# A change to a kernel

A Trainium2 kernel in Tile. Each change is traced through the code before it is run; then its result is given, and at the end why.

## The inputs

From the reference program:

~~~python
D_MODEL = 1024
BATCH = 1
SEQ = 1024
DEPTH = 1
DEC_BATCH = 1
DEC_SEQ = 32
PAST_LEN = 512
CHUNK = 64
D_MIX = D_MODEL
D_CONV = D_MIX // 2
D_RET = D_MIX - D_CONV
N_RET_HEADS = 4
HEAD_DIM = D_RET // N_RET_HEADS
CONV_WIDTH = 31
D_FF = 2816
ROPE_THETA = 10000.0
EPS = 1e-6
D_IN = 2 * D_CONV + 4 * D_RET
kernel_name = "hybrid_conformer_retention_stream_step"
_first_inputs = setup_inputs
_narrow_inputs = setup_inputs
~~~

The reference program's inputs, by name, type and shape:

~~~text
x_prompt: float32 [1, 1024, 1024]
x_sample: float32 [1, 32, 1024]
state_conv: float32 [1, 1, 30, 512]
state_ret: float32 [1, 1, 4, 128, 128]
ffn1_norm_pre: float32 [1, 1024]
ffn1_w_gate: float32 [1, 1024, 2816]
ffn1_w_up: float32 [1, 1024, 2816]
ffn1_w_down: float32 [1, 2816, 1024]
ffn1_norm_post: float32 [1, 1024]
mix_norm_pre: float32 [1, 1024]
w_in: float32 [1, 1024, 3072]
conv_w: float32 [1, 31, 512]
conv_b: float32 [1, 512]
conv_ln_g: float32 [1, 512]
conv_ln_b: float32 [1, 512]
ret_gn_g: float32 [1, 512]
w_out: float32 [1, 1024, 1024]
mix_norm_post: float32 [1, 1024]
ffn2_norm_pre: float32 [1, 1024]
ffn2_w_gate: float32 [1, 1024, 2816]
ffn2_w_up: float32 [1, 1024, 2816]
ffn2_w_down: float32 [1, 2816, 1024]
ffn2_norm_post: float32 [1, 1024]
~~~

## The kernel

This version passes the check below.

~~~python
import heapq
from contextlib import ExitStack
import numpy as np
import concourse.bass as bass
import concourse.tile as tile
from concourse import mybir
from concourse._compat import with_exitstack
F32 = mybir.dt.float32
F32R = mybir.dt.float32r
AF = mybir.ActivationFunctionType
ALU = mybir.AluOpType
P = 128
D = 1024
KD = D // P
FF = 2816
NF = FF // P
TS = 32
TP = 1024
T = TS + TP
PAST = 512
CH = [(0, 416), (416, 384), (800, 256)]
RCH = [[(0, TS), (32, P), (160, P), (288, P)], [(0, P), (128, P), (256, P)], [(0, P), (128, P)]]
GAP = 30
LCH = [(0, 446), (446, 384), (830, 256)]
LGR = [[(0, P), (128, P), (256, P), (384, 62)], RCH[1], RCH[2]]
NCV = 4
CW = 31
H = 4
EPS = 1e-6
GAMMA = [1.0 - 2.0 ** (-5 - h) for h in range(H)]
VEC = {}
_o = 0
for _n, _w in (("f1pre", 8), ("f1post", 8), ("mpre", 8), ("mpost", 8), ("f2pre", 8), ("f2post", 8),
               ("cw", NCV * CW), ("cb", NCV), ("lg", NCV), ("lb", NCV), ("gn", H), ("zc", H), ("ex", H)):
    VEC[_n] = _o
    _o += _w
NVEC = _o
TB = 4
NWL = 7
TAP = 1.5
RT = (3.0, 8.0, 1.0, 4.0)
PN = (11.0, 12.0, 9.0)
GROUPS = [[0, 1], [2, 3], [4, 5, 6], [7, 8, 9], [10, 11, 12], [13, 14, 15], [16, 17, 18], [19, 20, 21]]
@with_exitstack
def layer_kernel(ctx: ExitStack, tc: tile.TileContext, a: dict, o: dict):
    nc = tc.nc
    PS = bass.MemoryType.PSUM
    cst = ctx.enter_context(tc.tile_pool(name="cst", bufs=1))
    wsp = ctx.enter_context(tc.tile_pool(name="wsp", bufs=6))
    raw = ctx.enter_context(tc.tile_pool(name="raw", bufs=2))
    yp = ctx.enter_context(tc.tile_pool(name="yp", bufs=1))
    act = ctx.enter_context(tc.tile_pool(name="act", bufs=17))
    tmp = ctx.enter_context(tc.tile_pool(name="tmp", bufs=2))
    sml = ctx.enter_context(tc.tile_pool(name="sml", bufs=2))
    psm = ctx.enter_context(tc.tile_pool(name="psm", bufs=4, space=PS))
    pss = ctx.enter_context(tc.tile_pool(name="pss", bufs=2, space=PS))
    drm = ctx.enter_context(tc.tile_pool(name="drm", bufs=1, space=bass.MemoryType.DRAM))
    vec = cst.tile([P, NVEC], F32, name="vec")
    idn = cst.tile([P, P], F32, name="idn")
    idh = cst.tile([P, P], F32, name="idh")
    one = cst.tile([P, P], F32, name="one")
    mhalf = cst.tile([P, 4], F32, name="mhalf")
    on512 = cst.tile([P, P], F32, name="on512")
    rcol = [cst.tile([P, 4], F32, name=f"rcol{c}") for c in range(len(CH))]
    rbc = [cst.tile([P, n], F32, name=f"rbc{c}") for c, (_, n) in enumerate(CH)]
    uid = [0]
    def nm(s):
        uid[0] += 1
        return f"{s}_{uid[0]}"
    now = [0.0]
    pend = []
    def later(dt, fn):
        uid[0] += 1
        heapq.heappush(pend, (now[0] + dt, uid[0], fn))
    def advance(dt):
        now[0] += dt
        while pend and pend[0][0] <= now[0]:
            heapq.heappop(pend)[2]()
    def step():
        t, _, fn = heapq.heappop(pend)
        now[0] = max(now[0], t)
        fn()
    def flush():
        while pend:
            step()
    ready = [False] * len(CH)
    waiting = [[] for _ in CH]
    def scaled(c, fn):
        if ready[c]:
            fn()
        else:
            waiting[c].append(fn)
    def col(name, i):
        return vec[:, VEC[name] + i:VEC[name] + i + 1]
    def weight(src, eng=None, pieces=1):
        r = raw.tile([P, KD, P], F32, name=nm("raw"), tag="raw")
        hi = wsp.tile([P, KD, P], F32R, name=nm("whi"), tag="wh")
        lo = wsp.tile([P, KD, P], F32R, name=nm("wlo"), tag="wl")
        s, m = src.rearrange("p (k c) -> p k c", k=KD), KD // pieces
        def piece(i):
            e = slice(i * m, (i + 1) * m)
            nc.sync.dma_start(out=r[:, e], in_=s[:, e])
            nc.scalar.activation(hi[:, e], r[:, e], AF.Copy)
            (eng or nc.gpsimd).tensor_tensor(lo[:, e], r[:, e], hi[:, e], ALU.subtract)
        if pieces > 1:
            return (hi, lo), piece
        piece(0)
        return hi, lo
    def xtile(c, dt, s):
        return act.tile([P, CH[c][1]], dt, name=nm(s), tag=f"x{c}")
    def ttile(n, s, tag="t"):
        return tmp.tile([P, LCH[0][1]], F32, name=nm(s), tag=tag, bufs=TB if tag == "t" else 1 if tag == "dg" else 2)[:, :n]
    def gemm(ps, wx, start=True, stop=True):
        last = len(wx) - 1
        n = ps.shape[1]
        for i, ((wh, wl), (xh, xl)) in enumerate(wx):
            nc.tensor.matmul(ps, wh, xh, start=start and i == 0, stop=False)
            nc.tensor.matmul(ps, wh, xl, start=False, stop=False)
            nc.tensor.matmul(ps, wl, xh, start=False, stop=stop and i == last)
            advance(3 * (n / 2400 + 0.0025))
    def ytile(c, k, s):
        return yp.tile([P, CH[c][1]], F32, name=nm(s), tag=f"y{c}_{k}")
    def proj(c, w, xn, s):
        while len(xn[c]) < KD or None in xn[c]:
            step()
        p = mmt(CH[c][1], s)
        gemm(p, [((w[0][:, k], w[1][:, k]), xn[c][k]) for k in range(KD)])
        return p
    def mmt(n, s):
        return psm.tile([P, 512], F32, name=nm(s), tag="mm")[:, :n]
    def stt(n, s, tag="st"):
        return pss.tile([P, 512], F32, name=nm(s), tag=tag)[:, :n]
    def norm(ss, n, groups, inv, ident, done, rpre=None, rout=None, dt=(1.0, 2.5)):
        def first():
            m = len(groups)
            sp = stt(4, "sp")
            for j, (r0, w) in enumerate(groups):
                e = min(r0 + P, n)
                nc.tensor.matmul(sp[:e - r0, j:j + 1], ss[:, r0:e], one[:, 0:1], start=True, stop=True)
            full = [(P, 0, m)] if min(w for _, w in groups[-1:]) == P else [(P, 0, m - 1), (groups[-1][1], m - 1, m)]
            v = sml.tile([P, 4], F32, name=nm("v"), tag="v")
            r = rout if rout is not None else sml.tile([P, 4], F32, name=nm("r"), tag="r")
            for w, j0, j1 in full:
                vv, ss_, rr = v[:w, j0:j1], sp[:w, j0:j1], r[:w, j0:j1]
                if rpre is not None:
                    rp = rpre[:w, j0:j1]
                    t = sml.tile([P, 4], F32, name=nm("v2"), tag="v2")[:w, j0:j1]
                    nc.vector.tensor_tensor(t, ss_, rp, ALU.mult)
                    nc.vector.tensor_tensor(t, t, rp, ALU.mult)
                    ss_ = t
                nc.vector.tensor_scalar(vv, ss_, inv, EPS, ALU.mult, ALU.add)
                nc.gpsimd.tensor_tensor(rr, vv, mhalf[:w, j0:j1], ALU.pow)
                if rpre is not None:
                    nc.vector.tensor_tensor(rr, rr, rp, ALU.mult)
            dg = ttile(n, "dg", "dg")
            runs = []
            for j, (r0, w) in enumerate(groups):
                if runs and runs[-1][2] == w:
                    runs[-1][3] += 1
                else:
                    runs.append([j, r0, w, 1])
            for j, r0, w, k in runs:
                nc.vector.tensor_tensor(
                    dg[:w, r0:r0 + k * w].rearrange("p (j i) -> p j i", j=k),
                    ident[:w, None, :w].to_broadcast([w, k, w]),
                    r[:w, j:j + k, None].to_broadcast([w, k, w]),
                    ALU.mult,
                )
            def second():
                bc = stt(n, "bc", "op")
                for _, r0, w, k in runs:
                    nc.tensor.matmul(bc[:, r0:r0 + k * w], one[:w, :], dg[:w, r0:r0 + k * w], start=True, stop=True)
                done(bc)
            later(dt[1], second)
        later(dt[0], first)
    def square(s, t, n, pool=False):
        q = ttile(n, "ss", "ss") if s is None else ttile(n, "sq")
        if pool:
            nc.gpsimd.tensor_tensor(q, t, t, ALU.mult)
        else:
            nc.scalar.activation(q, t, AF.Square)
        if s is None:
            s = q
        else:
            nc.vector.tensor_tensor(s, s, q, ALU.add)
        return s
    def split_x(c, xs, g, k):
        hi = xtile(c, F32R, "xh")
        lo = xtile(c, F32R, "xl")
        nc.scalar.activation(hi, xs, AF.Copy, scale=col(g, k))
        nc.vector.scalar_tensor_tensor(lo, xs, col(g, k), hi, ALU.mult, ALU.subtract)
        return hi, lo
    def pre_norm(c, ss, dt=(1.0, 2.5)):
        n = CH[c][1]
        ready[c] = False
        def done(bc):
            nc.scalar.activation(rbc[c], bc, AF.Copy)
            ready[c] = True
            while waiting[c]:
                waiting[c].pop(0)()
        norm(ss, n, RCH[c], 1.0 / D, idn, done, rout=rcol[c], dt=dt)
    def load_x(c, src, ks=range(KD), new=None):
        o0, n = CH[c]
        xs = []
        for k in ks:
            t = new(c, k, "x") if new else xtile(c, F32, "x")
            nc.sync.dma_start(out=t, in_=src[k, :, o0:o0 + n])
            xs.append(t)
        return xs
    def post_norm(c, ss, ys, xs, g, half, dst, gpre, rpre, nxt):
        o0, n = CH[c]
        ready[c] = False
        def done(bc):
            s2 = None
            for k in range(KD):
                nc.vector.scalar_tensor_tensor(ys[k], ys[k], col(g, k), bc, ALU.mult, ALU.mult)
                (nc.vector if gpre is None and k % 2 else nc.gpsimd).tensor_tensor(xs[k], xs[k], ys[k], ALU.add)
                nc.sync.dma_start(out=dst[k, :, o0:o0 + n], in_=xs[k])
                if gpre:
                    nxt[c].append(split_x(c, xs[k], gpre, k))
                    s2 = square(s2, xs[k], n)
            if gpre:
                pre_norm(c, s2, (PN[c], 2.5))
        norm(ss, n, RCH[c], 1.0 / D, idh if half else idn, done, rpre=rpre)
    def glu_unit(c, wg, wu, xn, ffp, out, interleave=False):
        n = CH[c][1]
        if interleave:
            pg, pu = mmt(n, "pg"), mmt(n, "pu")
            for k in range(KD):
                for ps, w in ((pg, wg), (pu, wu)):
                    gemm(ps, [((w[0][:, k], w[1][:, k]), xn[c][k])], k == 0, k == KD - 1)
        else:
            pg = proj(c, wg, xn, "pg")
            pu = proj(c, wu, xn, "pu")
        def finish():
            tg = ttile(n, "tg", "sg")
            nc.vector.tensor_tensor(tg, pg, rbc[c], ALU.mult)
            sg = ttile(n, "sg")
            nc.scalar.activation(sg, tg, AF.Silu)
            h32 = ttile(n, "h32")
            nc.vector.tensor_tensor(h32, sg, pu, ALU.mult)
            hi = ffp.tile([P, n], F32R, name=nm("hh"), tag=f"hh{c}")
            lo = ffp.tile([P, n], F32R, name=nm("hl"), tag=f"hl{c}")
            nc.scalar.activation(hi, h32, AF.Copy)
            nc.vector.tensor_tensor(lo, h32, hi, ALU.subtract)
            out[c] = (hi, lo)
        scaled(c, finish)
    def ffn(xn, wgu, wdn, res, gpost, dst, gpre, ffp, ws=None, order=(0, 1, 2)):
        ys = [[None] * KD for _ in CH]
        nxt = [[] for _ in CH]
        for gi, grp in enumerate(GROUPS):
            hs = {}
            runs = [grp[:2]] + [[f] for f in grp[2:]] if gi == 0 else [[f] for f in grp]
            for run in runs:
                ws = ws or [(weight(wgu[f, 0]), weight(wgu[f, 1])) for f in run]
                for c in order:
                    for f, (wg, wu) in zip(run, ws):
                        glu_unit(c, wg, wu, xn, ffp, hs.setdefault(f, {}), c == order[0] and f == run[0] and order[0] != 0)
                ws, order = None, range(len(CH))
            wd = [weight(wdn[f]) for f in grp]
            last = gi == len(GROUPS) - 1
            if last:
                xs = [load_x(c, res) for c in range(len(CH))]
            for c, (o0, n) in enumerate(CH):
                ss = None
                for k in range(KD):
                    pd = mmt(n, "pd")
                    gemm(pd, [((w[0][:, k], w[1][:, k]), hs[f][c]) for f, w in zip(grp, wd)])
                    if gi == 0:
                        ys[c][k] = ytile(c, k, "y")
                        nc.scalar.activation(ys[c][k], pd, AF.Copy)
                    else:
                        nc.vector.tensor_tensor(ys[c][k], ys[c][k], pd, ALU.add)
                    if last:
                        ss = square(ss, ys[c][k], n)
                if last:
                    post_norm(c, ss, ys[c], xs[c], gpost, True, dst, gpre, rcol[c], nxt)
        return nxt
    def mixer(xn, mx):
        W = CW - 1 + TS + CW - 1 + TP
        msk = mx.tile([P, P], F32, name="msk")
        nc.sync.dma_start(out=msk, in_=a["msk"])
        cos, sin = [], []
        for c, (o0, n) in enumerate(CH):
            for lst, k, x in ((cos, 4, "cos"), (sin, 5, "sin")):
                t = ytile(c, k, x)
                nc.sync.dma_start(out=t, in_=a[x][:, o0:o0 + n])
                lst.append(t)
        rv = mx.tile([P, len(CH), 4, H], F32, name="rv")
        ut = []
        for i in range(NCV):
            u = mx.tile([P, W], F32, name=nm("u"), tag="uc", bufs=5)
            nc.sync.dma_start(out=u[:, 0:CW - 1], in_=a["sconv"][:, i, :])
            nc.gpsimd.memset(u[:, CW - 1 + TS:2 * (CW - 1) + TS], 0.0)
            ut.append(u)
        def glu(c, i, pb, pa):
            o0, n = CH[c]
            tb = ttile(n, "tb", "sg")
            nc.vector.tensor_tensor(tb, pb, rbc[c], ALU.mult)
            sg = ttile(n, "sgm")
            nc.scalar.activation(sg, tb, AF.Sigmoid)
            ta = ttile(n, "ta")
            nc.vector.tensor_tensor(ta, pa, rbc[c], ALU.mult)
            u = ut[i]
            if c == 0:
                nc.gpsimd.tensor_tensor(u[:, CW - 1:CW - 1 + TS], sg[:, :TS], ta[:, :TS], ALU.mult)
                nc.gpsimd.tensor_tensor(u[:, 2 * (CW - 1) + TS:2 * (CW - 1) + n], sg[:, TS:], ta[:, TS:], ALU.mult)
            else:
                nc.gpsimd.tensor_tensor(u[:, 2 * (CW - 1) + o0:2 * (CW - 1) + o0 + n], sg, ta, ALU.mult)
        for i0 in (0, 2):
            pair = [(i, weight(a["wb"][i]), weight(a["wa"][i])) for i in (i0, i0 + 1)]
            for c, (o0, n) in enumerate(CH):
                for i, wb, wa in pair:
                    pb = proj(c, wb, xn, "pb")
                    pa = proj(c, wa, xn, "pa")
                    scaled(c, lambda c=c, i=i, pb=pb, pa=pa: glu(c, i, pb, pa))
            if i0 == 0:
                for c, (o0, n) in enumerate(CH):
                    nc.gpsimd.tensor_tensor(cos[c], cos[c], rbc[c], ALU.mult)
                    nc.gpsimd.tensor_tensor(sin[c], sin[c], rbc[c], ALU.mult)
                    for j, (_, L) in enumerate(RCH[c]):
                        nc.vector.tensor_scalar(rv[:L, c, j], vec[:L, VEC["zc"]:VEC["zc"] + H], rcol[c][:L, j:j + 1], None, ALU.mult)
        cv = []
        def conv():
            for i in range(NCV):
                u = ut[i]
                nc.sync.dma_start(out=o["convs"][:, i, :], in_=u[:, TS:TS + CW - 1])
                nc.sync.dma_start(out=o["convp"][:, i, :], in_=u[:, W - (CW - 1):])
                cc = mx.tile([P, W], F32, name=nm("cv"), tag="uc", bufs=5)[:, :W - (CW - 1)]
                w = VEC["cw"] + i * CW
                m = W - (CW - 1)
                nc.vector.tensor_scalar(cc, u[:, 0:m], vec[:, w:w + 1], col("cb", i), ALU.mult, ALU.add)
                yield
                for j in range(1, CW):
                    nc.vector.scalar_tensor_tensor(cc, u[:, j:j + m], vec[:, w + j:w + j + 1], cc, ALU.mult, ALU.add)
                    yield
                cv.append(cc)
        taps = conv()
        def tap():
            if next(taps, 0) is None:
                later(TAP, tap)
        tap()
        r32 = [[None] * len(CH) for _ in range(H)]
        S = {}
        cr = [[None] * KD for _ in CH]
        def retain(h, c, j, r0, L, t):
            smp = L == TS
            o0 = CH[c][0]
            q, k, v = (t[x][:, r0:r0 + L] for x in "qkv")
            def first():
                kp = stt(P, "kp")
                nc.tensor.transpose(kp[:L], k, idn)
                sp = stt(L, "spp")
                nc.tensor.matmul(sp[:L], k, q, start=True, stop=True)
                kt = sml.tile([P, P], F32, name=nm("kt"), tag="kt")
                nc.scalar.activation(kt[:L], kp[:L], AF.Copy, scale=float(GAMMA[h] ** L))
                vp = stt(P, "vp")
                nc.tensor.transpose(vp[:L], v, idn)
                vt = sml.tile([P, P], F32, name=nm("vt"), tag="vt")
                nc.scalar.activation(vt[:L], vp[:L], AF.Copy, scale=rv[:L, c, j, h:h + 1])
                sm = sml.tile([P, P], F32, name=nm("sm"), tag="sm")
                nc.vector.tensor_tensor(sm[:L, :L], sp[:L], msk[:L, :L], ALU.mult)
                later(RT[0], lambda: second(kt, vt, sm))
            def second(kt, vt, sm):
                if smp:
                    R = sml.tile([P, P], F32, name=nm("st0"), tag="st0", bufs=1)
                    nc.sync.dma_start(out=R, in_=a["sret"][:, h, :])
                else:
                    R = S.get(h)
                up = stt(P, "up")
                nc.tensor.matmul(up, kt[:L], vt[:L], start=True, stop=True)
                op = stt(P, "op", "op")
                nc.tensor.matmul(op[:L], sm[:L, :L], vt[:L], start=True, stop=R is None)
                if R is not None:
                    nc.tensor.matmul(op[:L], q, R, start=False, stop=True)
                Sn = sml.tile([P, P], F32, name=nm("S"), tag="S", bufs=3)
                if R is None:
                    nc.scalar.activation(Sn, up, AF.Copy)
                else:
                    nc.vector.scalar_tensor_tensor(Sn, R, float(GAMMA[h] ** L), up, ALU.mult, ALU.add)
                if smp:
                    nc.sync.dma_start(out=o["rets"][:, h, :], in_=Sn)
                else:
                    S[h] = Sn
                    if o0 + r0 + L == T:
                        nc.sync.dma_start(out=o["retp"][:, h, :], in_=Sn)
                bs = sml.tile([P, 6], F32, name=nm("bs"), tag="bs")
                mv = sml.tile([P, 2], F32, name=nm("mv"), tag="mv")
                nc.vector.bn_stats(bs[:L], op[:L])
                nc.vector.bn_aggr(mv[:L], bs[:L])
                rs = sml.tile([P, 2], F32, name=nm("rs"), tag="rs")
                nc.vector.tensor_scalar(rs[:L, 0:1], mv[:L, 1:2], vec[:L, VEC["ex"] + h:VEC["ex"] + h + 1], None, ALU.add)
                nc.gpsimd.tensor_tensor(rs[:L, 1:2], rs[:L, 0:1], mhalf[:L, 0:1], ALU.pow)
                on = sml.tile([P, P], F32, name=nm("on"), tag="on")
                nc.vector.tensor_scalar(on[:L], op[:L], mv[:L, 0:1], rs[:L, 1:2], ALU.subtract, ALU.mult)
                later(RT[1], lambda: third(on))
            def third(on):
                rp = stt(L, "rp")
                nc.tensor.transpose(rp, on[:L], idn[:L, :L])
                if r32[h][c] is None:
                    r32[h][c] = ytile(c, h, "r32")
                r = r32[h][c][:, r0:r0 + L]
                nc.vector.scalar_tensor_tensor(r, rp, col("gn", h), t["g"][:, r0:r0 + L], ALU.mult, ALU.mult)
                if j == len(RCH[c]) - 1 and h == H - 1:
                    for hh in range(H):
                        n = CH[c][1]
                        hi = xtile(c, F32R, "rh")
                        lo = xtile(c, F32R, "rl")
                        nc.scalar.activation(hi, r32[hh][c], AF.Copy)
                        nc.vector.tensor_tensor(lo, r32[hh][c], hi, ALU.subtract)
                        cr[c][NCV + hh] = (hi, lo)
            later(RT[2] + RT[3] * j, first)
        def conv_norm(c):
            l0, n = LCH[c]
            cs = [cv[i][:, l0:l0 + n] for i in range(NCV)]
            s = ttile(n, "cs", "ss")
            nc.gpsimd.tensor_tensor(s, cs[0], cs[1], ALU.add)
            nc.gpsimd.tensor_tensor(s, s, cs[2], ALU.add)
            nc.gpsimd.tensor_tensor(s, s, cs[3], ALU.add)
            def mean():
                mb = stt(n, "mb", "op")
                nc.tensor.matmul(mb, on512, s, start=True, stop=True)
                s2 = None
                for i in range(NCV):
                    nc.vector.tensor_tensor(cs[i], cs[i], mb, ALU.subtract)
                    s2 = square(s2, cs[i], n)
                norm(s2, n, LGR[c], 1.0 / (NCV * P), idn, scale)
            def scale(bc):
                for i in range(NCV):
                    cn = ttile(n, "cn")
                    nc.vector.tensor_tensor(cn, cs[i], bc, ALU.mult)
                    nc.scalar.activation(cn, cn, AF.Silu, scale=col("lg", i), bias=col("lb", i))
                    hi = xtile(c, F32R, "ch")
                    lo = xtile(c, F32R, "cl")
                    for d0, s0, m in ([(0, 0, TS), (TS, TS + GAP, n - TS - GAP)] if c == 0 else [(0, 0, n)]):
                        nc.scalar.activation(hi[:, d0:d0 + m], cn[:, s0:s0 + m], AF.Copy)
                        nc.vector.tensor_tensor(lo[:, d0:d0 + m], cn[:, s0:s0 + m], hi[:, d0:d0 + m], ALU.subtract)
                    cr[c][i] = (hi, lo)
            later(2.5, mean)
        for h in range(H):
            w = {x: weight(a["w" + x][h]) for x in "qkvg"}
            for c, (o0, n) in enumerate(CH):
                ts_ = {}
                for x in "qkvg":
                    p = proj(c, w[x], xn, "p" + x)
                    t = mx.tile([P, CH[0][1]], F32, name=nm(x), tag=x, bufs=2)[:, :n] if x in "qk" else ytile(c, 6 if x == "v" else 7, x)
                    if x in "qk":
                        sw = ttile(n, "sw")
                        nc.scalar.activation(sw[0:64], p[64:128], AF.Copy)
                        nc.scalar.activation(sw[64:128], p[0:64], AF.Copy)
                        nc.vector.tensor_tensor(t, p, cos[c], ALU.mult)
                        nc.gpsimd.tensor_tensor(sw, sw, sin[c], ALU.mult)
                        nc.gpsimd.tensor_tensor(t, t, sw, ALU.add)
                    elif x == "v":
                        nc.scalar.activation(t, p, AF.Copy)
                    else:
                        nc.vector.tensor_tensor(t, p, rbc[c], ALU.mult)
                        nc.scalar.activation(t, t, AF.Silu)
                    ts_[x] = t
                for j, (r0, L) in enumerate(RCH[c]):
                    retain(h, c, j, r0, L, ts_)
                if h == H - 1:
                    for _ in taps:
                        pass
                    conv_norm(c)
        return cr
    def out_proj(cr, res, gpost, dst, gpre):
        nxt = [[] for _ in CH]
        xs = {}
        ys = [[] for _ in CH]
        for cs in ((0, 1), (2,)):
            ss = {c: None for c in cs}
            for k0 in range(0, KD, 2):
                ws = [weight(a["wo"][k]) for k in (k0, k0 + 1)]
                for c in cs:
                    n = CH[c][1]
                    for k, w in enumerate(ws, k0):
                        p = proj(c, w, cr, "po")
                        y = ytile(c, k, "y")
                        nc.scalar.activation(y, p, AF.Copy)
                        ys[c].append(y)
                        ss[c] = square(ss[c], y, n)
            for c in cs:
                xs[c] = load_x(c, res)
                post_norm(c, ss[c], ys[c], xs[c], gpost, False, dst, gpre, None, nxt)
        return nxt
    x1 = drm.tile([KD, P, T], F32, name="x1")
    x2 = drm.tile([KD, P, T], F32, name="x2")
    with tc.manual_schedule(engines={mybir.EngineType.PE}):
        nc.sync.dma_start(out=vec, in_=a["vec"])
        nc.vector.memset(one, 1.0)
        nc.vector.memset(mhalf, -0.5)
        nc.vector.memset(on512, 1.0 / (NCV * P))
        xn = [None] * len(CH)
        first = [weight(a["wgu1"][0, 0], pieces=2), weight(a["wgu1"][0, 1], nc.vector, 2)]
        c = 2
        xs, xn[c] = [], []
        for i in range(2):
            for _, piece in first:
                piece(i)
            ks = range(i * KD // 2, (i + 1) * KD // 2)
            xs += load_x(c, a["x"], ks, ytile)
            xn[c] += [split_x(c, xs[k], "f1pre", k) for k in ks]
        nc.sync.dma_start(out=idn, in_=a["idn"])
        nc.vector.tensor_scalar(idh, idn, 0.5, None, ALU.mult)
        ws = [tuple(w for w, _ in first), (weight(a["wgu1"][1, 0], nc.vector), weight(a["wgu1"][1, 1]))]
        def stat(c, xs, dt):
            ss = None
            for k in range(KD):
                ss = square(ss, xs[k], CH[c][1])
            pre_norm(c, ss, dt)
        later(3.0, lambda x=xs: stat(2, x, (3.5, 2.0)))
        for c, dt in ((0, 18.0), (1, 32.0)):
            xs = load_x(c, a["x"], new=ytile)
            xn[c] = [split_x(c, xs[k], "f1pre", k) for k in range(KD)]
            later(dt - 4.0, lambda c=c, x=xs: stat(c, x, (4.0, 2.0)))
        with tc.tile_pool(name="ff1", bufs=3) as ffp:
            xn = ffn(xn, a["wgu1"], a["wd1"], a["x"], "f1post", x1, "mpre", ffp, ws, (2, 0, 1))
        with tc.tile_pool(name="mx", bufs=1) as mx:
            xn = out_proj(mixer(xn, mx), x1, "mpost", x2, "f2pre")
        with tc.tile_pool(name="ff2", bufs=3) as ffp:
            ffn(xn, a["wgu2"], a["wd2"], x2, "f2post", o["y"], None, ffp)
            flush()
def constants():
    half = P // 2
    pos = np.concatenate([np.arange(PAST, PAST + TS), np.arange(TP)]).astype(np.float32)
    inv = (np.float64(10000.0) ** (-np.arange(half) / half)).astype(np.float32)
    ang = (pos[None, :] * inv[:, None]).astype(np.float32).astype(np.float64)
    cos, sin = np.cos(ang), np.sin(ang)
    s = P ** -0.5
    g = np.array(GAMMA)
    i = np.arange(P)
    msk = i[None, :] >= i[:, None]
    zc = s * g[None, :] ** (-(i[:, None] + 1.0))
    ex = EPS * g[None, :] ** (-2.0 * (i[:, None] + 1.0))
    f = lambda v: np.ascontiguousarray(v, dtype=np.float32)
    return dict(
        cos=f(np.concatenate([cos, cos])), sin=f(np.concatenate([-sin, sin])),
        msk=f(msk), idn=f(np.eye(P)),
    ), f(np.concatenate([zc, ex], axis=1))
def kernel(**inputs):
    import concourse.bacc as bacc
    from concourse.bass_utils import run_bass_kernel_spmd
    w = {k: np.asarray(v) for k, v in inputs.items()}
    def tiles(m):
        kk, nn = m.shape[0] // P, m.shape[1] // P
        return np.ascontiguousarray(m.reshape(kk, P, nn, P).transpose(2, 1, 0, 3)).reshape(nn, P, kk * P)
    def cols(v):
        return v.reshape(-1, P).T
    arrays, tails = constants()
    x = np.concatenate([w["x_sample"][0], w["x_prompt"][0]], axis=0)
    arrays["x"] = np.ascontiguousarray(x.T).reshape(KD, P, T)
    for i in ("1", "2"):
        arrays["wgu" + i] = np.stack([tiles(w[f"ffn{i}_w_gate"][0]), tiles(w[f"ffn{i}_w_up"][0])], axis=1)
        arrays["wd" + i] = np.ascontiguousarray(w[f"ffn{i}_w_down"][0]).reshape(NF, P, D)
    win = tiles(w["w_in"][0])
    for n, j in (("wa", 0), ("wb", 4), ("wq", 8), ("wk", 12), ("wv", 16), ("wg", 20)):
        arrays[n] = np.ascontiguousarray(win[j:j + 4])
    arrays["wo"] = tiles(w["w_out"][0])
    arrays["sconv"] = np.ascontiguousarray(w["state_conv"][0, 0].T.reshape(NCV, P, CW - 1).transpose(1, 0, 2))
    arrays["sret"] = np.ascontiguousarray(w["state_ret"][0, 0].transpose(1, 0, 2))
    arrays["vec"] = np.ascontiguousarray(np.concatenate(
        [cols(w[n][0]) for n in ("ffn1_norm_pre", "ffn1_norm_post", "mix_norm_pre", "mix_norm_post", "ffn2_norm_pre", "ffn2_norm_post")]
        + [w["conv_w"][0].T.reshape(NCV, P, CW).transpose(1, 0, 2).reshape(P, NCV * CW)]
        + [cols(w[n][0]) for n in ("conv_b", "conv_ln_g", "conv_ln_b", "ret_gn_g")] + [tails], axis=1))
    nc = bacc.Bacc("TRN2", target_bir_lowering=False, num_devices=1, dynamic_dma_scratch_size=1024)
    ins = {k: nc.dram_tensor("in_" + k, v.shape, mybir.dt.from_np(v.dtype), kind="ExternalInput").ap() for k, v in arrays.items()}
    shapes = {"y": (KD, P, T), "convp": (P, NCV, CW - 1), "convs": (P, NCV, CW - 1), "retp": (P, H, P), "rets": (P, H, P)}
    outs = {k: nc.dram_tensor("out_" + k, s, F32, kind="ExternalOutput").ap() for k, s in shapes.items()}
    with tile.TileContext(nc) as tc:
        layer_kernel(tc, ins, outs)
    r = run_bass_kernel_spmd(nc, [{"in_" + k: v for k, v in arrays.items()}], core_ids=[0]).results[0]
    y = r["out_y"].reshape(D, T).T
    conv = lambda v: v.transpose(2, 1, 0).reshape(1, 1, CW - 1, NCV * P)
    ret = lambda v: v.transpose(1, 0, 2)[None, None]
    return (np.ascontiguousarray(y[None, TS:]), np.ascontiguousarray(y[None, :TS]), conv(r["out_convp"]), ret(r["out_retp"]),
            conv(r["out_convs"]), ret(r["out_rets"]))
~~~

## The check

Each version is built for the chip and then run in the instruction-level simulator with its race detector on. The run must end, and the outputs must be finite and agree with the reference within bounds. A version can fail by a data race, a semaphore race, a deadlock, NaN or inf, wrong values, a read of memory that it has not written, or a refusal by the build. The simulator fills memory that was never written with NaN and refuses most reads of bytes that still belong to an earlier tile. Tile gives a tile its slot at its first write; tiles of one tag take their slots in the order in which the code first writes them, while other ready work may be reordered; a deadlock over slots is found when the kernel is built. The race detector takes semaphore waits and drains, with what follows from them, as order. Queue order serves between TensorE's matmuls and transposes, except in the row-tile case below; on another engine it does not order a compute instruction's write after an earlier compute instruction's read, whatever the distance. It also counts as data races, when nothing orders them, two engines on one PSUM bank and 32-partition quadrant, reads included; two matmuls from different row tiles of one tiling mode into one bank and quadrant; and two Pool instructions in which different Q7 cores both read or both write the same 16 partitions, the cores being counted from each operand's start partition. A wait on an engine's compute instruction covers its earlier compute instructions. Most reads of SBUF or PSUM bytes last written under another tensor's name are refused, padding included.

## Change 1, to the kernel above

~~~diff
--- before.py
+++ after.py
@@ -39,8 +39,9 @@
 NWL = 7
 TAP = 1.5
 RT = (3.0, 8.0, 1.0, 4.0)
-PN = (11.0, 12.0, 9.0)
-GROUPS = [[0, 1], [2, 3], [4, 5, 6], [7, 8, 9], [10, 11, 12], [13, 14, 15], [16, 17, 18], [19, 20, 21]]
+PN = (3.0, 2.5)
+PT = 0.004
+GROUPS = [[0, 1], [2, 3, 4], [5, 6, 7], [8, 9, 10], [11, 12, 13], [14, 15, 16], [17, 18, 19], [20, 21]]
 @with_exitstack
 def layer_kernel(ctx: ExitStack, tc: tile.TileContext, a: dict, o: dict):
     nc = tc.nc
@@ -210,17 +211,19 @@
     def post_norm(c, ss, ys, xs, g, half, dst, gpre, rpre, nxt):
         o0, n = CH[c]
         ready[c] = False
+        def one_tile(bc, k, s2):
+            nc.vector.scalar_tensor_tensor(ys[k], ys[k], col(g, k), bc, ALU.mult, ALU.mult)
+            (nc.vector if gpre is None and k % 2 else nc.gpsimd).tensor_tensor(xs[k], xs[k], ys[k], ALU.add)
+            nc.sync.dma_start(out=dst[k, :, o0:o0 + n], in_=xs[k])
+            if gpre:
+                nxt[c].append(split_x(c, xs[k], gpre, k))
+                s2 = square(s2, xs[k], n)
+            if k + 1 < KD:
+                later(PT * n if gpre else 0, lambda: one_tile(bc, k + 1, s2))
+            elif gpre:
+                pre_norm(c, s2, PN)
         def done(bc):
-            s2 = None
-            for k in range(KD):
-                nc.vector.scalar_tensor_tensor(ys[k], ys[k], col(g, k), bc, ALU.mult, ALU.mult)
-                (nc.vector if gpre is None and k % 2 else nc.gpsimd).tensor_tensor(xs[k], xs[k], ys[k], ALU.add)
-                nc.sync.dma_start(out=dst[k, :, o0:o0 + n], in_=xs[k])
-                if gpre:
-                    nxt[c].append(split_x(c, xs[k], gpre, k))
-                    s2 = square(s2, xs[k], n)
-            if gpre:
-                pre_norm(c, s2, (PN[c], 2.5))
+            one_tile(bc, 0, None)
         norm(ss, n, RCH[c], 1.0 / D, idh if half else idn, done, rpre=rpre)
     def glu_unit(c, wg, wu, xn, ffp, out, interleave=False):
         n = CH[c][1]
@@ -248,33 +251,39 @@
     def ffn(xn, wgu, wdn, res, gpost, dst, gpre, ffp, ws=None, order=(0, 1, 2)):
         ys = [[None] * KD for _ in CH]
         nxt = [[] for _ in CH]
+        def down(gi, grp, wd, hs, c, last):
+            n = CH[c][1]
+            ss = None
+            for k in range(KD):
+                pd = mmt(n, "pd")
+                gemm(pd, [((w[0][:, k], w[1][:, k]), hs[f][c]) for f, w in zip(grp, wd)])
+                if gi == 0:
+                    ys[c][k] = ytile(c, k, "y")
+                    nc.scalar.activation(ys[c][k], pd, AF.Copy)
+                else:
+                    nc.vector.tensor_tensor(ys[c][k], ys[c][k], pd, ALU.add)
+                if last:
+                    ss = square(ss, ys[c][k], n)
+            return ss
         for gi, grp in enumerate(GROUPS):
-            hs = {}
-            runs = [grp[:2]] + [[f] for f in grp[2:]] if gi == 0 else [[f] for f in grp]
-            for run in runs:
+            hs = {f: {} for f in grp}
+            last = gi == len(GROUPS) - 1
+            for run in [grp] if last else [grp[:2]] + [[f] for f in grp[2:]] if gi == 0 else [[f] for f in grp]:
                 ws = ws or [(weight(wgu[f, 0]), weight(wgu[f, 1])) for f in run]
+                if last:
+                    wd = [weight(wdn[f]) for f in grp]
                 for c in order:
                     for f, (wg, wu) in zip(run, ws):
-                        glu_unit(c, wg, wu, xn, ffp, hs.setdefault(f, {}), c == order[0] and f == run[0] and order[0] != 0)
+                        glu_unit(c, wg, wu, xn, ffp, hs[f], c == order[0] and f == run[0] and order[0] != 0)
+                    if last:
+                        xs = load_x(c, res)
+                        ss = down(gi, grp, wd, hs, c, last)
+                        post_norm(c, ss, ys[c], xs, gpost, True, dst, gpre, rcol[c], nxt)
                 ws, order = None, range(len(CH))
-            wd = [weight(wdn[f]) for f in grp]
-            last = gi == len(GROUPS) - 1
-            if last:
-                xs = [load_x(c, res) for c in range(len(CH))]
-            for c, (o0, n) in enumerate(CH):
-                ss = None
-                for k in range(KD):
-                    pd = mmt(n, "pd")
-                    gemm(pd, [((w[0][:, k], w[1][:, k]), hs[f][c]) for f, w in zip(grp, wd)])
-                    if gi == 0:
-                        ys[c][k] = ytile(c, k, "y")
-                        nc.scalar.activation(ys[c][k], pd, AF.Copy)
-                    else:
-                        nc.vector.tensor_tensor(ys[c][k], ys[c][k], pd, ALU.add)
-                    if last:
-                        ss = square(ss, ys[c][k], n)
-                if last:
-                    post_norm(c, ss, ys[c], xs[c], gpost, True, dst, gpre, rcol[c], nxt)
+            if not last:
+                wd = [weight(wdn[f]) for f in grp]
+                for c in order:
+                    down(gi, grp, wd, hs, c, last)
         return nxt
     def mixer(xn, mx):
         W = CW - 1 + TS + CW - 1 + TP
~~~

### Trace

1. The diff, hunk by hunk.
 - `PN` becomes the pair `(3.0, 2.5)`, `PT = 0.004` is new, and `GROUPS` is cut differently (sizes 2, 3×6, 2).
 - `post_norm`: the loop over k becomes `one_tile`, one call per k, each queueing the next with `later(PT * n if gpre else 0, ...)`. It touches tags `ss` (2 slots), `t` (`TB = 4`), `x{c}`, `y{c}_{k}`, and `bc` in PSUM tag `op`.
 - `ffn`: the down projection becomes `down`. In the last group, glu, `load_x`, `down` and `post_norm` run per chunk, with `wd` loaded before the glu.

2. Groups and weights. The groups still cover 0..21 once each. The last run holds 2×2 gate/up weights plus 2 down weights, six pairs, and `wsp` has `bufs=6`. Tags `hh{c}`/`hl{c}` hold at most 3 live tiles, and `bufs=3`. Both fit.

3. Closure names. `lambda: one_tile(bc, k + 1, s2)` captures parameters of its own call, and `s2` is not rebound after the lambda is made. No late-binding error.

4. Slots of `x{c}` (17). In the last group `load_x(c, res)` follows the only run's last use of `xn[c]`, so the 16 old tiles drain. While tile k is split, live tiles are 8−k residuals plus 2(k+1) new ones: 10 at k=0, 13 at k=3, 17 at k=7. It just fits.

5. Does the mixer read `rbc[c]` before it is rewritten? The `cos`/`sin` multiplies come after projections for c=0 and c=1, 32 units of 3·(416/2400+0.0025)=0.5275 and 32 of 0.4875, about 32.5 µs. The chain for c=2 takes about 3.5 + 7·1.024 + 5.5 ≈ 16 µs plus rounding. The rewrite is traced first. That holds.

6. Does `cos` on tag `y2_4` take the slot of `ys[2][4]` while `one_tile(…, 4)` is still to be traced? The new tile must wait for the old one's accessors. Those need `bc` and `xs`, none of which needs `cos`, and TensorE's next projections do not read `cos` either. No cycle there.

7. Tag `ss` in ffn1's last group (2 slots). Counting from `post_norm(0)`, in µs:
 - s2 of c0 lives from about 4.4 to 21.5.
 - The `down` sum of c1 lives from about 15.6 to 24.7.
 - s2 of c1 lives from about 27.3 to 42.3.
 - The `down` sum of c2 lives from about 33.9 to 40.2.
 - s2 of c2 starts at about 42.8.
 Never more than two, so this place closes.

8. Tag `ss` in `out_proj`, where chunks 0 and 1 are post-normed together: `for c in cs: ... post_norm(...)` makes no `advance` between the two calls. Call the old sums A and B. Both norms queue `first` at +1.0, then the c=2 projections begin, each `advance` being 3·(256/2400+0.0025)=0.3275.
 - Unit 4 (1.31): both `first` run; A and B get their last reads.
 - Unit 8 (2.62): the first c=2 projection ends, and `ss[c] = square(ss[c], y, n)` first writes E, the c=2 sum.
 - Unit 12 (3.93): both `second` run, c0 then c1, each calling `done` and `one_tile(bc, 0, None)`. These first write C (c0's s2), then D (c1's s2).
 The tag's order is E, C, D. A and B free two slots; E and C take them. D must wait for E or C.

9. When can E or C be released? E's last reader is `post_norm(2)`'s `first`, after all eight c=2 projections (unit 64 and later) and after all of E's squares. C's last reader is the matmul in `pre_norm`'s `first`, queued only after c0's k=7 tile. Steps are 0.004·416=1.664, rounded to 6 units for c0, and 1.536, rounded to 5 units for c1. So c0's tile k is at unit 12+6k (k=7 at 54) and c1's at 12+5k.

10. What do the squares hold meanwhile? In `square` with s given, `q = ttile(n, "sq")` takes a slot of tag `t` (4 slots) and keeps it until `nc.vector.tensor_tensor(s, s, q, ALU.add)`. For c1 that addition needs D, which has no slot. The q writes read only `xs[k]`, so nothing delays them. First writes of tag `t`, in code order:
 - unit 16: E's q1; 17: D's q1; 18: C's q1
 - 22: D's q2; 24: C's q2 and E's q2
 - 27: D's q3; 30: C's q3
 - 32: D's q4, traced inside `advance` before E's q3, which follows that projection
 - 36: C's q4; later D's q5..q7, C's q5..q7 and E's rest
 The q tiles of C and E up to unit 30 are added and released. D's q1, q2, q3 and q4 are not, and from unit 32 they fill all four slots.

11. The cycle. C's q4 needs a `t` slot; all four are held by D's q1..q4. These are freed by additions into D. D's first write needs an `ss` slot, held by C and E. C is released only after its q4..q7 are added and its norm matmul runs; E also needs q3 onward from tag `t`. Could reordering escape? Each tag's first writes keep code order, so C's q4 cannot overtake D's q4, nor D overtake E or C. The stop does not depend on engine timing.

12. Does the same count condemn the old code? There `done` wrote all eight squares of c0 in one go, so C's q1..q7 stood before every q of D in tag `t`. C could finish, and its norm matmul 11 µs later freed the slot D needed; TensorE's c=2 projections in between need only the `y` copies, not the squares. The interleaving of two chains is what closes the ring, so the count agrees with that version passing.

13. PSUM tag `op` (2 slots): the two `bc` tiles now live until c1's unit 47 and c0's unit 54. The next `bc` would come at about unit 65, so there is no extra fault there.

14. Weighing. Weights, x slots, scale timing and ffn1's `ss` close. The ring between tags `ss` and `t` in `out_proj` is certain on every schedule, and slot deadlocks are found at build, before any value is computed. The forecast is a deadlock, reported while scheduling the tail of the mixer's output projection.

Verdict before the run: it deadlocks (chance of passing: 5 in 100).

### Result

The version deadlocked.

~~~text
DeadlockException: Deadlock detected!
Tile ss_2377_11636 (needed by I-11637, InstActivation from kernel.py::182) is waiting for a slot of tag 'ss' of pool 'tmp' (bufs=2); all of that tag's slots are held by ss_2367_11600, ss_2372_11625.
Tile sq_2420_11794 (needed by I-11795, InstActivation from kernel.py::182) is waiting for a slot of tag 't' of pool 'tmp' (bufs=4); all of that tag's slots are held by sq_2390_11678, sq_2398_11713, sq_2409_11754, sq_2417_11789.
Tile xl_2444_11880 (needed by I-11882, InstTensorScalarPtr from kernel.py::192) is waiting for a slot of tag 'x1' of pool 'act' (bufs=17); all of that tag's slots are held by x_2340_11523, x_2345_11533, x_2346_11535, x_2347_11537, xh_2375_11632, xh_2388_11674, xh_2396_11709, xh_2407_11750, xh_2415_11785, xh_2432_11838, xh_2443_11879, xl_2376_11633, xl_2389_11675, xl_2397_11710, xl_2408_11751, xl_2416_11786, xl_2433_11839.
Tile xl_2452_11918 (needed by I-11920, InstTensorScalarPtr from kernel.py::192) is waiting for a slot of tag 'x0' of pool 'act' (bufs=17); all of that tag's slots are held by x_2335_11515, x_2336_11517, x_2337_11519, x_2338_11521, xh_2370_11621, xh_2392_11687, xh_2400_11725, xh_2411_11769, xh_2428_11825, xh_2439_11869, xh_2451_11917, xl_2371_11622, xl_2393_11688, xl_2401_11726, xl_2412_11770, xl_2429_11826, xl_2440_11870.
Tile x_2484_12037 (needed by I-12038, InstDMACopy from kernel.py::208) is waiting for a slot of tag 'x2' of pool 'act' (bufs=17); all of that tag's slots are held by ch_2233_10958, ch_2236_10965, ch_2239_10972, cl_2234_10959, cl_2237_10966, cl_2240_10973, rh_2267_11081, rh_2269_11085, rh_2271_11089, rh_2273_11093, rl_2268_11082, rl_2270_11086, rl_2272_11090, rl_2274_11094, x_2481_12031, x_2482_12033, x_2483_12035.
[cut]
~~~

## Trying a fix

Steps 8 to 11 found it: `ss_2377_11636` is D, `ss_2367_11600` and `ss_2372_11625` are E and C, and `sq_2420_11794` is C's q4 behind D's four held squares in tag `t`. Three sums are live together, so tag `ss` needs a third slot.

~~~diff
--- before.py
+++ after.py
@@ -111,5 +111,5 @@
         return act.tile([P, CH[c][1]], dt, name=nm(s), tag=f"x{c}")
     def ttile(n, s, tag="t"):
-        return tmp.tile([P, LCH[0][1]], F32, name=nm(s), tag=tag, bufs=TB if tag == "t" else 1 if tag == "dg" else 2)[:, :n]
+        return tmp.tile([P, LCH[0][1]], F32, name=nm(s), tag=tag, bufs=TB if tag == "t" else 1 if tag == "dg" else 3 if tag == "ss" else 2)[:, :n]
     def gemm(ps, wx, start=True, stop=True):
         last = len(wx) - 1
~~~

E, C and D each get a slot, so every square in tag `t` is added and released; the sum for chunk 2's own post-norm comes after C's norm matmul. The new slot costs 1,792 bytes per partition. With `mx` open the pools total about 222,560, hence about 224,352 of 229,376, with the 1,024 set by `dynamic_dma_scratch_size` still to fit. A second fault in the second `ffn` remains possible, but its counts close. Chance of passing: 86 in 100.

The patched version passed the check.

The run confirms that three `ss` slots cure the ring for the build; the patched version was not run on a chip. Nothing of the change is given up and no order is added, only 1,792 bytes per partition. The cause misreads one tile: "`sq_2420_11794` is C's q4" should be E's q3, since C's tile for k=4, the one that q4 squares, is split only at `xh_2428_11825`.

## Why change 1 failed

The rule that decides is that tiles of one tag are first written in the order in which the code writes them; it stands in the check's text. Before the change, `done` traced all of chunk 0's squares before any of chunk 1's. Chunk 0 could therefore finish and give up its `ss` slot, and no square of chunk 1 stood in front of its own in tag `t`.

On a chip. The build stops while the instructions are being ordered, so no program exists and nothing reaches a chip.

The trace in hindsight. The trace's forecast was right, and steps 8 to 11 decided it. The order of sums in step 8 and the units in step 10 hold on a recount.

Step 11 leads with chunk 0's fourth added square, while the message shows chunk 2's third at the head of the wait. Step 10 had already put that one next at unit 32, and step 11 names it too.

The patched version's pass supports the closings of steps 2 to 6 and 13, since it keeps those lines. It does not test step 7, which counts against two `ss` slots where the patched version has three. For that the failing run speaks: the holders of `ss` in its message are tiles of `out_proj`, so the earlier `ss` tiles of ffn1 had all had their slots. Step 12 rests on tracing, and the original kernel's pass agrees with it.

To carry over. When a loop that fills an accumulator is split into queued pieces, so that two chains interleave, list each tag's first writes in the new code order. Check that no scratch slots can fill with tiles whose only release is an addition into an accumulator still waiting for its own slot.
